# A change to a kernel

A Trainium2 kernel in Tile. Each change is traced through the code before it is run; then its result is given, and at the end why.

## The inputs

From the reference program:

~~~python
D_MODEL = 1024
BATCH = 1
SEQ = 512
DEPTH = 2
DEC_BATCH = 8
DEC_SEQ = 8
PAST_LEN = 4096
PAGE_SIZE = 128
N_MIXERS = 2
N_A = (DEPTH + 1) // 2
N_B = DEPTH // 2
A_WIDTH = 2 * D_MODEL
A_CONV = 3
B_WIDTH = 2 * D_MODEL
B_CONV = 4
B_HEADS = 4
B_DK = B_WIDTH // B_HEADS
B_DV = B_WIDTH // B_HEADS
B_CHUNK = 64
RMS_EPS = 1e-6
LN_EPS = 1e-5
kernel_name = "hybrid_shortconv_mlstm_step"
_drawn_inputs = setup_inputs
def setup_inputs(seed: int = 0) -> dict:
    key = jax.random.key(seed)
    ks = jax.random.split(key, 24)
    f32 = jnp.float32
    def nrm(k, shape, scale):
        return jax.random.normal(k, shape, f32) * scale
    ig_bias = nrm(ks[19], (N_B, B_HEADS), 0.1)
    fg_bias = jnp.linspace(3.0, 6.0, B_HEADS, dtype=f32)[None, :] + nrm(ks[20], (N_B, B_HEADS), 0.01)
    return {
        'x_prompt': nrm(ks[0], (BATCH, SEQ, D_MODEL), 1.0),
        'x_sample': nrm(ks[1], (DEC_BATCH, DEC_SEQ, D_MODEL), 1.0),
        'state_conv_a': nrm(ks[2], (N_A, DEC_BATCH, A_CONV - 1, A_WIDTH), 1.0),
        'state_conv_b': nrm(ks[3], (N_B, DEC_BATCH, B_CONV - 1, B_WIDTH), 1.0),
        'state_C': nrm(ks[4], (N_B, DEC_BATCH, B_HEADS, B_DK, B_DV), B_DK ** -0.5),
        'state_n': nrm(ks[5], (N_B, DEC_BATCH, B_HEADS, B_DK), B_DK ** -0.5),
        'state_m': nrm(ks[6], (N_B, DEC_BATCH, B_HEADS), 1.0),
        'norm_w': 1.0 + nrm(ks[7], (DEPTH, D_MODEL), 0.02),
        'final_norm_w': 1.0 + nrm(ks[8], (D_MODEL,), 0.02),
        'a_w_in': nrm(ks[9], (N_A, D_MODEL, 4 * A_WIDTH), D_MODEL ** -0.5),
        'a_conv_w': nrm(ks[10], (N_A, A_CONV, A_WIDTH), A_CONV ** -0.5),
        'a_w_out': nrm(ks[11], (N_A, A_WIDTH, D_MODEL), A_WIDTH ** -0.5),
        'b_w_in': nrm(ks[12], (N_B, D_MODEL, 2 * B_WIDTH), D_MODEL ** -0.5),
        'b_conv_w': nrm(ks[13], (N_B, B_CONV, B_WIDTH), B_CONV ** -0.5),
        'b_conv_b': nrm(ks[14], (N_B, B_WIDTH), 0.02),
        'b_w_q': nrm(ks[15], (N_B, B_WIDTH, B_HEADS * B_DK), B_WIDTH ** -0.5),
        'b_w_k': nrm(ks[16], (N_B, B_WIDTH, B_HEADS * B_DK), B_WIDTH ** -0.5),
        'b_w_v': nrm(ks[17], (N_B, B_WIDTH, B_HEADS * B_DV), B_WIDTH ** -0.5),
        'b_w_if': nrm(ks[18], (N_B, 3 * B_WIDTH, 2 * B_HEADS), (3 * B_WIDTH) ** -0.5),
        'b_b_if': jnp.concatenate([ig_bias, fg_bias], axis=-1),
        'b_skip': 1.0 + nrm(ks[21], (N_B, B_WIDTH), 0.02),
        'b_onorm_w': 1.0 + nrm(ks[22], (N_B, B_WIDTH), 0.02),
        'b_w_out': nrm(ks[23], (N_B, B_WIDTH, D_MODEL), B_WIDTH ** -0.5),
    }
def setup_inputs(seed=0):
    import zlib
    import numpy as np
    out = dict(_drawn_inputs(seed))
    spreads = {}
    factors = {}
    for name, (base, spread) in spreads.items():
        noise = np.random.default_rng([zlib.crc32(name.encode()), seed]).standard_normal(out[name].shape)
        drawn = base * np.exp(spread * noise) if base else spread * noise
        out[name] = __import__('jax').numpy.asarray(drawn.astype(out[name].dtype))
    for name, factor in factors.items():
        out[name] = (out[name] * factor).astype(out[name].dtype)
    return out
~~~

## The kernel

This version passes the check below. Parts that the changes do not touch are left out, as marked.

~~~python
from collections import deque
from contextlib import ExitStack, nullcontext
import numpy as np
import concourse.bass as bass
from concourse import mybir
F32 = mybir.dt.float32
F32R = mybir.dt.float32r
BF16 = mybir.dt.bfloat16
AF = mybir.ActivationFunctionType
ALU = mybir.AluOpType
PSUM = bass.MemoryType.PSUM
DRAM = bass.MemoryType.DRAM
P = 128
D = 1024
W = 2048
KD = D // P
NW = W // P
NH = 4
NP = 512
NS = 64
NT = NP + NS
BIG = 2.0 ** 100
KSCALE = 512.0 ** -0.5
HALVES = ((0, 256, 256), (256, 576, 512))
COLS = {}
# ... lines 26 to 31 left out
NCOL = _n
CST = {}
# ... lines 34 to 38 left out
NCST = _n
N_SLOT = 70
HT = NT // 2
PACE = 6.9
NSQ = 4
# ... lines 44 to 46 left out
LAG = 6
AHEAD = 2
FH = 2
SECOND = tuple(range(2, 16))
FI = 1
EARLY = 6.9
NEARLY = 5
SLOTS = {}
WARM = 28
KEEP = 3
def trunk(tc, io):
    nc = tc.nc
    ctx = ExitStack()
    with ctx:
        act = ctx.enter_context(tc.tile_pool(name="act", bufs=N_SLOT))
        wpool = ctx.enter_context(tc.tile_pool(name="wpool", bufs=2))
        const = ctx.enter_context(tc.tile_pool(name="const", bufs=1))
        small = ctx.enter_context(tc.tile_pool(name="small", bufs=2))
        accs = [None, None]
        bank_tag = ["blk"]
        def accumulators(name, blocks=None):
            for i in (1,) if blocks is None else (1, 0):
                if accs[i] is not None:
                    accs[i][0].close()
                    accs[i] = None
            for i in (0, 1) if blocks else (1,):
                stack = ctx.enter_context(ExitStack())
                accs[i] = stack, stack.enter_context(tc.tile_pool(name=f"{name}{i}", bufs=4, space=PSUM))
        loads = {}
        def load_buffers(tag, name, bufs=None):
            for t in ("C", "raw") if tag == "raw" else ("C",):
                if t in loads:
                    loads.pop(t)[0].close()
            stack = ctx.enter_context(ExitStack())
            loads[tag] = stack, stack.enter_context(tc.tile_pool(name=name, bufs=1)), bufs
        def load_tile(name, tag):
            uid[0] += 1
            return loads[tag][1].tile([P, 2, 512], F32, name=f"{name}{uid[0]}", tag=tag, bufs=loads[tag][2])
        dram = ctx.enter_context(tc.tile_pool(name="dram", bufs=1, space=DRAM))
        uid = [0]
        layer0 = [False]
        def X(n=NT, name="x"):
            uid[0] += 1
            if layer0[0]:
                return loads["C"][1].tile([P, n], F32, name=f"{name}{uid[0]}", tag="X", bufs=7)
            if name == "pu":
                return T(n, name=name)
            return loads["C"][1].tile([P, n], F32, name=f"{name}{uid[0]}", tag=name, bufs=3 if name == "ws" else 1)
        def T(n=NT, dt=F32, name="t"):
            uid[0] += 1
            SLOTS[f"{name}{uid[0]}"] = n
            return act.tile([P, n], dt, name=f"{name}{uid[0]}", tag="T")
        def R(n=NT, name="r"):
            return T(n, F32R, name)
        def mm(name="mm"):
            uid[0] += 1
            return accs[1][1].tile([P, 1024], F32, name=f"{name}{uid[0]}", tag="mm", bufs=2)
        def block(name="blk"):
            uid[0] += 1
            return accs[0][1].tile([P, 512], F32, name=f"{name}{uid[0]}", tag="blk", bufs=4)[:, 0:HT]
        def bank(name="b"):
            uid[0] += 1
            return accs[bank_tag[0] == "b1"][1].tile([P, 512], F32, name=f"{name}{uid[0]}", tag=bank_tag[0], bufs=4)
        def S(shape, dt=F32, name="s", bufs=2):
            uid[0] += 1
            return small.tile(shape, dt, name=f"{name}{uid[0]}", tag=name, bufs=bufs)
        def flat(acc, n=NT):
            return acc[:, 256:256 + n]
# ... lines 115 to 118 left out
        cols = const.tile([P, NCOL], F32, name="cols")
        cst = const.tile([P, NCST], F32, name="cst")
        g16 = const.tile([16, 42], F32, name="g16")
        def col(name, i=0):
            return cols[:, COLS[name] + i:COLS[name] + i + 1]
        def c(name, a=0, b=None):
            o, n = CST[name]
            return cst[:, o + a:o + (n if b is None else b)]
        last_hi, last_act = [], [None]
        def split(src, scale=None, n=NT):
            hi, lo = R(n, "hi"), R(n, "lo")
            if scale is None:
                nc.scalar.copy(hi, src)
                nc.vector.tensor_tensor(lo, src, hi.bitcast(F32), ALU.subtract)
            else:
                last_hi[:] = [nc.scalar.activation(hi, src, AF.Copy, scale=scale).ins]
                nc.vector.scalar_tensor_tensor(lo, src, scale, hi.bitcast(F32), ALU.mult, ALU.subtract)
            return hi, lo
        latest = [None]
        def later_load(**kw):
            with tc.issue_after(latest[0]):
                load(**kw)
        work = deque()
        def run(n=1):
            for _ in range(min(n, len(work))):
                work.popleft()()
        slow = deque()
        def drip():
            if slow:
                slow.popleft()()
        stream = deque()
        clock = [0.0, None]
        def tick(us):
            if clock[1] is not None:
                clock[0] += us
                while stream and clock[0] >= clock[1]:
                    clock[0] -= clock[1]
                    stream.popleft()[1]()
                    if len(stream) == 32 - NEARLY:
                        clock[1] = PACE
        def weight_tile():
            return load_tile("wr", "raw").rearrange("p a (k x) -> p (a k) x", x=P)
        def split_weights(raw, i, keep=False):
            if keep:
                hi, lo = [R(512, n).rearrange("p (k x) -> p k x", x=P) for n in ("kh", "kl")]
            else:
                uid[0] += 1
                hi = wpool.tile([P, 4, P], F32R, name=f"wh{uid[0]}", tag="hi", bufs=4)
                lo = wpool.tile([P, 4, P], F32R, name=f"wl{uid[0]}", tag="lo", bufs=4)
            last_act[0] = nc.scalar.copy(hi, raw[:, 4 * i:4 * i + 4, :]).ins
            nc.vector.tensor_tensor(lo, raw[:, 4 * i:4 * i + 4, :], hi.bitcast(F32), ALU.subtract)
            return hi, lo
        def raw_weights(chunk):
            raw = weight_tile()
            latest[0] = load(out=raw, in_=io["wts"][chunk]).ins
            return raw
        def weights(chunk, keep=False, raw=None):
            if raw is None:
                raw = raw_weights(chunk)
            return [split_weights(raw, i, keep) for i in range(2)]
        def step(acc, w, xs, k, first, last, parts=HALVES):
            hi, lo = w[k // 4]
            xh, xl = xs[k]
            for p, (a, x) in enumerate(((hi, xh), (hi, xl), (lo, xh))):
                for i, j, o in parts:
                    nc.tensor.matmul(acc[:, o:o + j - i], a[:, k % 4, :], x[:, i:j], start=(first and k == 0 and p == 0),
                                     stop=(last and k == 7 and p == 2))
        def products(acc, w, xs, first, last, pops=(), parts=HALVES, hook=None):
            fence = nullcontext
            for k in range(8):
                if hook and hook[0] == k:
                    ins = hook[1]()
                    fence = lambda: tc.issue_after(ins)
                with fence():
                    step(acc, w, xs, k, first, last, parts)
                if k in pops:
                    run()
                tick(0.735 if len(parts) == 2 else 0.36)
        def gemm(chunk0, nchunk, xs, pops=()):
            acc = mm("acc")
            for c_ in range(nchunk):
                products(acc, weights(chunk0 + c_), xs[8 * c_:8 * c_ + 8], c_ == 0, c_ == nchunk - 1, pops)
            return acc
        def parts_of(src):
            uid[0] += 1
            n = src.shape[1]
            hi, lo = [wpool.tile([P, n, P], F32R, name=f"w{t[0]}{uid[0]}", tag=t if n == 4 else t[0] + "x",
                                 bufs=4 if n == 4 else 2) for t in ("hi", "lo")]
            last_act[0] = nc.scalar.copy(hi, src).ins
            nc.vector.tensor_tensor(lo, src, hi.bitcast(F32), ALU.subtract)
            return hi, lo
        def mixed(xa, xb):
            a, b = T(name="fa"), T(name="fb")
            nc.vector.tensor_tensor(a[:, 0:HT], xa[:, 0:HT], xa[:, HT:NT], ALU.subtract)
            nc.vector.tensor_tensor(a[:, HT:NT], xb[:, HT:NT], a[:, 0:HT], ALU.add)
            nc.vector.tensor_tensor(b[:, 0:HT], xa[:, HT:NT], xb[:, HT:NT], ALU.subtract)
            nc.vector.tensor_tensor(b[:, HT:NT], xb[:, 0:HT], a[:, HT:NT], ALU.subtract)
            return split(a), split(b)
        def blocks_of(a, b, b11, xb):
            (ah, al), (bh, bl), (xh, xl) = a, b, xb
            f, g = slice(0, HT), slice(HT, NT)
            return {"t1": (ah[:, f], al[:, f]), "t2": (ah[:, g], al[:, g]), "t3": (bh[:, f], bl[:, f]),
                    "t4": (bh[:, g], bl[:, g]), "b11": b11, "b21": (xh[:, f], xl[:, f]), "b22": (xh[:, g], xl[:, g])}
        def forms(xa, xb):
            a, b = mixed(xa, xb)
            o = R(name="hl")
            nc.scalar.copy(o[:, 0:HT], xa[:, 0:HT])
            nc.vector.tensor_tensor(o[:, HT:NT], xa[:, 0:HT], o[:, 0:HT].bitcast(F32), ALU.subtract)
            return blocks_of(a, b, (o[:, 0:HT], o[:, HT:NT]), split(xb))
        ahead_of = {}
        def block_sums(r1, r2, n):
            a11, a12, a21, a22 = [r[:, i:n:2, :] for r in (r1, r2) for i in range(2)]
            s1, s2 = ([X(512, name="ws").rearrange("p (k x) -> p k x", x=P) for _ in range(2)] if n == 8 else
                      X(512, name="ws").rearrange("p (s k x) -> s p k x", s=2, x=P))
            nc.vector.tensor_tensor(s1, a21, a22, ALU.add)
            nc.vector.tensor_tensor(s2, s1, a11, ALU.add)
            return a11, a12, a21, a22, s1, s2
# ... lines 236 to 255 left out
        def block_pair(c1, c2, fs, xs, out1, out2, add, mid=None, then=None, pops=0, groups=None,
# ... lines 257 to 265 left out
            def product(bank_, block_, form, start):
                ws = [parts_of(g[block_]) for g in groups]
                for n, (w, g) in enumerate(zip(ws, fs)):
                    for j, forms_ in enumerate(g):
                        hi, lo = forms_[form]
                        for i, (a, x) in enumerate(((w[0], hi), (w[0], lo), (w[1], hi))):
                            nc.tensor.matmul(bank_, a[:, j, :], x, start=(start and n + j + i == 0),
                                             stop=(n == len(groups) - 1 and j == len(g) - 1 and i == 2), skip_group_check=True)
            def add_up(out, block_):
                for g in groups:
                    tt(g[out], g[out], g[block_], ALU.add)
# ... lines 277 to 291 left out
            product(bx, a12, "b21", False)
            if not layer0[0]:
                add_up(a21, a11)
            run(pops)
            if pops:
                drip()
            product(by, a21, "t3", False)
            if xs is None or add:
                nc.scalar.copy(p, by)
            else:
# ... lines 302 to 306 left out
            run(pops)
            mid = list(mid or ())
            for go in mid[0:2]:
                go()
# ... lines 311 to 343 left out
        def mark(w, x):
            for b in [block("mark") for _ in range(4)]:
                nc.tensor.matmul(b, w, x, start=True, stop=True)
        def plain(ba, bb, chunk, xs, start, w=()):
            w = w or weights(chunk)
            n = 4 * len(w)
            for k in range(n):
                (hi, lo), (xh, xl) = w[k // 4], xs[k]
                for i, (a, x) in enumerate(((hi, xh), (hi, xl), (lo, xh))):
                    for b, t in ((ba, 0), (bb, HT)):
                        nc.tensor.matmul(b, a[:, k % 4, :], x[:, t:t + HT], start=bool(start) and k == 0 and i == 0,
# ... lines 355 to 359 left out
        def gemm_pair(c1, c2, fs, xs, out1, out2, mid=None, then=None, pops=0):
            if (c1, c2) not in ahead_of:
                block_weights(c1, c2)
            block_pair(c1, c2, fs, xs, out1, out2, False, mid, then, pops)
        def gemm_first(c1, c2, fs, xs, out1, out2, mid, then):
            mid = [go() for go in mid]
            for c_, o in ((c1, out1), (c2, out2)):
                ba, bb = block(), block()
                plain(ba, bb, c_ + 1, xs, True)
                nc.scalar.copy(o[:, 0:HT], ba)
                nc.scalar.copy(o[:, HT:NT], bb)
            work.extend([lambda: None, *mid])
            block_pair(c1, c2, fs[0:4], None, out1, out2, True, then=then, pops=1)
        def sumsq(ssq, x, first, eng=nc.vector):
            if first:
                nc.scalar.activation(ssq, x, AF.Square)
            else:
                q = T(name="sq")
                nc.scalar.activation(q, x, AF.Square)
                eng.tensor_tensor(ssq, ssq, q, ALU.add)
        last_diag, last_sum = [], []
        def rms_columns(ssq, b, fast=False):
            n = ssq[0].shape[1] // b
            sums = bank("sums")[0:b, 0:n]
            for j, t in enumerate(ssq):
                for i in range(n):
                    last_sum[:] = [nc.tensor.matmul(sums[:, i:i + 1], t[:, b * i:b * i + b], c("ones", 0, 1), start=(i + j == 0),
                                                    stop=(i == n - 1 and j == len(ssq) - 1), skip_group_check=True).ins]
            m = S([P, 4], name="ms")[0:b, 0:n]
            nc.vector.tensor_scalar(m, sums, 1.0 / D, 1e-6, ALU.mult, ALU.add)
            r = S([P, 4], name="rs")[0:b, 0:n]
            if fast:
                nc.scalar.activation(r, sums, AF.Abs_reciprocal_sqrt, bias=col("eps")[0:b, :], scale=1.0 / D)
                t = S([P, 4], name="ts")[0:b, 0:n]
                nc.vector.scalar_tensor_tensor(t, r, -0.5, m, ALU.mult, ALU.mult)
# ... lines 395 to 399 left out
        def rms_spread(r):
            b, n = r.shape
            diag = T(b * n, name="diag")[0:b, :].rearrange("p (i t) -> p i t", t=b)
            acc = bank("rms")[:, 0:b * n]
            for i in range(n):
                last_diag[:] = [nc.vector.tensor_scalar(diag[:, i, :], ident[0:b, 0:b], r[:, i:i + 1], None, ALU.mult).ins]
                last_sum[:] = [nc.tensor.matmul(acc[:, b * i:b * i + b], c("ones")[0:b, :], diag[:, i, :],
                                                start=True, stop=True).ins]
            return acc
        def conv_steps(cv, u, ext, taps):
            n = len(taps)
            h = n - 1
            cs = cv[:, NP:NT].rearrange("p (b t) -> p b t", t=8)
            def first():
                nc.scalar.activation(cv, u, AF.Copy, scale=taps[h])
                nc.vector.tensor_copy(ext[:, :, h:h + 8], u[:, NP:NT].rearrange("p (b t) -> p b t", t=8))
            def tap(s):
                nc.vector.scalar_tensor_tensor(cv[:, s:NP], u[:, 0:NP - s], taps[h - s], cv[:, s:NP],
                                               ALU.mult, ALU.add)
                nc.vector.scalar_tensor_tensor(cs, ext[:, :, h - s:h - s + 8], taps[h - s], cs, ALU.mult, ALU.add)
            return [first] + [lambda s=s: tap(s) for s in range(1, n)]
        def conv(*args):
            for go in conv_steps(*args):
                go()
        load(out=cols, in_=io["cols"])
        half_ = const.tile([P, 8], F32, name="half")
        nc.gpsimd.memset(half_, -0.5)
        warm = const.tile([P, 256], BF16, name="warm")
        nc.vector.memset(warm, 0.0)
        def warm_up(n):
            b = bank("warm")
            for _ in range(n):
                ins = nc.tensor.matmul(b[:, 0:256], warm[:, 0:128], warm, start=True, stop=True).ins
            return ins
        accumulators("acc0", True)
        load_buffers("raw", "raw0", 4)
# ... lines 436 to 441 left out
        for k in range(KD):
            x = T(name="x")
            latest[0] = load(out=x, in_=io["xT"][k]).ins
            xs.append(x)
            if k in (0, 3):
                for c_ in range(2):
                    i = 4 * (k // 3)
                    latest[0] = load(out=raw01[c_][:, i:i + 4, :], in_=io["wts"][c_][:, i:i + 4, :]).ins
        acc01 = [mm("acc") for _ in range(2)]
        for k in range(KD):
            h1.append(split(xs[k], col("norm0", k)))
            if k in (0, 3):
                with tc.issue_after(last_hi[0]):
                    for c_ in range(2):
                        w01[c_].append(split_weights(raw01[c_], k // 3, True))
# ... lines 457 to 466 left out
        def raw_product(acc, w=None):
            if w is not None:
                products(acc, w, h1, True, True)
            raws.append(T(name="raw"))
            return nc.scalar.copy(raws[-1], flat(acc)).ins
        fs = []
        def first_blocks(j):
            for x, i in ((xs[2 * j], 2 * j), (xs[2 * j + 1], 2 * j + 1)):
                nc.vector.tensor_scalar(x, x, col("norm0", i), None, ALU.mult)
            b11 = [x[:, 0:HT] for x in h1[2 * j]]
            fs.append(blocks_of(*mixed(xs[2 * j], xs[2 * j + 1]), b11, h1[2 * j + 1]))
        raw_product(acc01[0])
        with tc.issue_after(raw_product(acc01[1])):
            w3 = weights(3)
            for k in range(NSQ, KD):
# ... lines 482 to 492 left out
        cpa = const.tile([P, NW, 2], F32, name="cpa")
# ... lines 494 to 496 left out
        for f in range(NW):
# ... lines 498 to 502 left out
            def gated(u=u, c_=cx[0], x=cx[1]):
                nc.vector.tensor_tensor(c_, c_, rb2, ALU.mult)
                nc.vector.tensor_tensor(u, x, c_, ALU.mult)
            def saved(u=u, cv=cv, f=f):
                nc.gpsimd.tensor_copy(cpa[:, f, :], u[:, NP - 2:NP])
                nc.vector.tensor_tensor(cv, cv, rb, ALU.mult)
# ... lines 509 to 512 left out
            if second:
                block_weights(4 * f + 2, 4 * f + 3)
            zb = [raw_weights(4 * f + i) for i in (2, 3)] if f and not second else None
            if f + 1 < NW:
                cx = [T(name="cx") if f < 11 else X(name="cx") for _ in range(2)]
            if f == 0:
# ... lines 519 to 525 left out
                mark(h1[0][0][:, 0:P], h1[0][0][:, 0:HT])
            elif f + 1 < NW:
                block_pair(4 * f + 4, 4 * f + 5, fs, None, *cx, False, pops=1)
            run(len(work))
            if 0 < f < NW - 2:
                block_weights(4 * f + 8, 4 * f + 9)
            def product(i):
                if f == 0:
                    return raws[i]
                acc = mm("acc")
                products(acc, weights(4 * f + i, raw=zb[i - 2]), h1, True, True)
                return flat(acc)
# ... lines 538 to 554 left out
        x1s = dram.tile([KD, P, NT], F32, name="x1s")
# ... lines 556 to 565 left out
        cpb = const.tile([P, NW, 3], F32, name="cpb")
        xcs = dram.tile([NW, P, NT], F32, name="xcs")
# ... lines 568 to 578 left out
        for f in range(NW):
# ... lines 580 to 595 left out
            if f >= 8:
                xm.append(split(u))
            elif f % 2:
                fm.append(forms(us[f - 1], u))
            cv = []
            def begin(f=f, u=u, ext_f=ext_f, cv=cv):
                cv.append(T(name="xc"))
                cv.extend(conv_steps(cv[0], u, ext_f, [col(f"cb{j}", f) for j in range(4)]))
                cv[1]()
            def end(f=f, u=u, ext=ext, cv=cv):
                nc.gpsimd.tensor_copy(cpb[:, f, :], u[:, NP - 3:NP])
                nc.scalar.activation(cv[0], cv[0], AF.Silu, bias=col("cbias", f))
                store_act(out=xcs[f], in_=cv[0])
                if f % 4 == 3:
                    store(out=io["exb_out"][f // 4], in_=ext)
                if f == NW - 1:
                    store(out=io["cpb_out"], in_=cpb)
# ... lines 613 to 619 left out
        def gates(group, tiles):
            w = S([P, P], name="wif")
            later_load(out=w, in_=io["wif"][group])
            for a, b, _ in HALVES:
                g = bank("g")
                for j in range(4):
                    nc.tensor.matmul(g[32 * j:32 * j + 32, 0:b - a], w[:, 32 * j:32 * j + 32], tiles[j][:, a:b],
                                     start=True, stop=True)
                if (a, group) == (0, 0) or (b, group) == (NT, 0):
                    nc.vector.tensor_copy(gacc[:, a:b], g[:, 0:b - a])
                else:
                    nc.vector.tensor_tensor(gacc[:, a:b], g[:, 0:b - a], gacc[:, a:b], ALU.add)
        def spread(t, dup, copy=nc.gpsimd.tensor_copy):
            for u in range(2):
                copy(
                    dup[:, 128 * u:128 * u + 128].rearrange("p (g s t) -> p g s t", g=4, s=4),
                    t[:, NP + 32 * u:NP + 32 * u + 32].rearrange("p (g t) -> p g t", t=8)
                    .unsqueeze(2).broadcast_to([P, 4, 4, 8]))
        def by_token(t, dup, scale, prompt, sample):
            pa, pb = bank("ta"), bank("tb")
            for it in range(4):
                nc.tensor.transpose(pa[:, 128 * it:128 * it + 128], t[:, 128 * it:128 * it + 128], ident)
            for u in range(2):
                nc.tensor.transpose(pb[:, 128 * u:128 * u + 128], dup[:, 128 * u:128 * u + 128], ident)
            ta, tb = T(512, name="ta"), T(256, name="tb")
            nc.scalar.activation(ta, pa, AF.Copy, scale=scale)
            nc.vector.tensor_scalar(tb, pb[:, 0:256], scale, None, ALU.mult)
            store_act(out=prompt, in_=ta.rearrange("p (i d) -> p i d", d=128))
            store(out=sample, in_=tb.rearrange("p (u d) -> p u d", d=128))
        vps = [dram.tile([P, 4, 512], F32, name=f"vps{h}") for h in range(NH)]
        kps = [dram.tile([4, P, 512], F32, name=f"kps{h}") for h in range(NH)]
        vss = [dram.tile([P, 2, 512], F32, name=f"vss{h}") for h in range(NH)]
        kss = [dram.tile([P, 2, 512], F32, name=f"kss{h}") for h in range(NH)]
# ... lines 653 to 656 left out
        def later_tile(f):
            x = T(name="x")
            later_load(out=x, in_=xcs[f])
            return x
        def mixed_load(j):
            xa, xb = later_tile(2 * j), later_tile(2 * j + 1)
            return lambda: fc.append(forms(xa, xb))
        def mixed_blocks(j):
            mixed_load(j)()
        def tokens(h, dt, v):
            dup = T(256, name="dup")
            spread(v, dup)
            s = slice(128 * dt, 128 * dt + 128)
            work.append(lambda: by_token(v, dup, 1.0, vps[h][:, :, s], vss[h][:, :, s]))
        for h in range(NH):
            vt = []
            for dt in (0, 2):
                f = 4 * h + dt
                pair = [T(name="v") for _ in range(2)]
                gemm_pair(96 + 2 * f, 98 + 2 * f, fm, xm, *pair, mid=[lambda j=j: mixed_blocks(j) for j in range(4)] if f == NW - 2 else None,
                          then=(100 + 2 * f, 102 + 2 * f) if f < NW - 2 else (176, 178))
                for i, v in enumerate(pair):
                    vt.append(v)
                    tokens(h, dt + i, v)
                if 4 <= f < 12:
                    work.extend(lambda f=8 + f - 4 + i: xc.append(split(later_tile(f))) for i in range(2))
            work.append(lambda h=h, vt=vt: gates(h, vt))
        assert not slow
        Sc, qcs = {}, {}
        FAR = (3, 0, 1)
        far = {h: [dram.tile([P, 512], F32, name=f"far{h}{i}") for i in range(3)] for h in FAR}
        nst = const.tile([P, NH, 2, 4, 4], F32, name="nst")
        def query_norm(st, dt, q):
            if dt == 0:
                st["qn"] = S([P, P], name="qn", bufs=3)
                nc.gpsimd.memset(st["qn"], 0.0)
            t = S([P, 64], name="qm")
            v = [a.rearrange("p (u g t) -> p u g t", u=2, t=8) for a in (q[:, NP:NT], t)]
            o = st["qn"].rearrange("p (g x) -> p g x", x=32)
            nc.gpsimd.tensor_tensor(v[1], v[0], nst[:, st["h"], :, dt, :].unsqueeze(3).broadcast_to([P, 2, 4, 8]), ALU.mult)
            for u in range(2):
                d = o[:, :, 8 * u:8 * u + 8]
                if dt:
                    nc.gpsimd.tensor_tensor(d, d, v[1][:, u], ALU.add)
                else:
                    nc.gpsimd.tensor_copy(d, v[1][:, u])
        later_load(out=nst.rearrange("p h u d g -> p (h u d g)"), in_=io["nst"])
        def unit(h, u, dt):
            uid[0] += 1
            halves = []
            for i in range(2):
                t = load_tile("c", "C")
                later_load(out=t, in_=io["cs"][(h * 2 + u) * 4 + dt][:, 2 * i:2 * i + 2])
                halves.append(t)
            return halves
        def query_state(st, ct, i):
            u, dt = divmod(i, 4)
            if i == 0:
                st["q"] = bank("qa")
            for g in (2, 3, 0, 1):
                nc.tensor.matmul(st["q"][32 * g:32 * g + 32, :],
                                 st["qp"][dt // 2][:, dt % 2, 128 * u + 32 * g:128 * u + 32 * g + 32],
                                 ct[g // 2][:, g % 2, :], start=(i == 0), stop=(i == 7))
            if i == 7:
                pn = bank("qn")
                nc.tensor.matmul(pn[:, 0:1], st["qn"], c("ones", 0, 1), start=True, stop=True)
                qc = T(513, name="qc")
                nc.scalar.copy(qc[:, 0:512], st["q"])
                nc.vector.tensor_copy(qc[:, 512:513], pn[:, 0:1])
                qcs[st["h"]] = qc
        def scores(st, dt):
            if dt == 0:
                st["s"] = [bank("s") for _ in range(3)]
            sb = st["s"]
            kh, kl = split(st["kt"][dt][:, 0:NP], n=NP)
            qh, ql = split(st["qt"][dt][:, 0:NP], n=NP)
            for p, (a, b) in enumerate(((kh, qh), (kh, ql), (kl, qh))):
                ends = dict(start=(dt == 0 and p == 0), stop=(dt == 3 and p == 2))
                nc.tensor.matmul(sb[0], a[:, 0:128], b[:, 0:512], **ends)
                nc.tensor.matmul(sb[1][:, 0:384], a[:, 128:256], b[:, 128:512], **ends)
                nc.tensor.matmul(sb[2][:, 0:256], a[:, 256:384], b[:, 256:512], **ends)
                nc.tensor.matmul(sb[1][:, 384:512], a[:, 384:512], b[:, 384:512], start=False, stop=ends["stop"],
                                 skip_group_check=True)
        def sample_scores(st, u):
            sb = st["s"]
            for dt in range(4):
                nc.tensor.matmul(sb[2][:, 256 + 128 * u:384 + 128 * u],
                                 st["kd"][dt // 2][:, 256 * (dt % 2) + 128 * u:256 * (dt % 2) + 128 * u + 128],
                                 st["qp"][dt // 2][:, dt % 2, 128 * u:128 * u + 128], start=(dt == 0), stop=(dt == 3))
            if u == 1:
                ss = [T(512, name="S") for _ in range(3)]
                nc.scalar.activation(ss[0], sb[0], AF.Copy, scale=KSCALE)
                nc.vector.tensor_scalar(ss[1], sb[1], KSCALE, None, ALU.mult)
                nc.scalar.activation(ss[2], sb[2], AF.Copy, scale=KSCALE)
                if st["h"] in far:
                    for t, d in zip(ss, far[st["h"]]):
                        store(out=d, in_=t)
                else:
                    Sc[st["h"]] = ss
        def second_norm(ms):
            for m in ms:
                nc.vector.scalar_tensor_tensor(xs[m], xs[m], col("norm1", m), rb, ALU.mult, ALU.mult)
                h2.append(split(xs[m]))
        h2 = []
        met = [(h, i) for h in FAR for i in range(8)]
        waiting = []
        def meet(h, i):
            query_state(heads[h], waiting.pop(), i)
            n = met.index((h, i)) + 1
            if n < len(met):
                waiting.append(unit(met[n][0], *divmod(met[n][1], 4)))
        heads = [dict(h=h, kt=[], qt=[], kd=[], qp=[]) for h in range(NH)]
        order = [4 * h + dt for h in (3, 0, 1, 2) for dt in range(4)]
        for h in (3, 0, 1, 2):
            st = heads[h]
            for dt in range(4):
                f = 4 * h + dt
                k, q = T(name="k"), T(name="q")
                def next_stage():
                    for m in range(KD):
                        x = T(name="x")
                        load(out=x, in_=x1s[m])
                        xs.append(x)
                    run(len(work))
                    second_norm(range(KD))
                if (h, dt) == (2, 3):
                    xs = []
                then = next(((128 + 4 * g, 130 + 4 * g, True) for i, g in enumerate(order) if i and order[i - 1] == f), None)
                if (h, dt) == (3, 0):
                    gemm_first(128 + 4 * f, 130 + 4 * f, fc, xc, k, q, [lambda j=j: mixed_load(j) for j in (4, 5)], then)
# ... lines 787 to 821 left out
        def z_tile(pops=()):
            f = sum(len(x) for x in zs.values())
            acc = gemm(192 + f, 1, h2, pops)
            z = T(name="z")
            if table:
                silu(z, flat(acc))
            else:
                nc.scalar.copy(z, flat(acc))
            zs[f // 4].append(z)
        table, last_silu, raw_z = [], [], []
        def silu(out, src):
            with tc.issue_after(table[0]):
                last_silu[:] = [nc.scalar.activation(out, src, AF.Silu).ins]
        def silu_table():
            with tc.issue_after(last_exp[0].ins):
                table.append(nc.scalar.preload_act_table_set("silu_and_others").ins)
            raw_z.extend(t for h in range(NH) for t in zs[h])
        keep = T(name="keep")
        load(out=keep[0:16, :], in_=io["keep"])
        G = {}
        def bt(ap):
            return ap.rearrange("p (b t) -> p b t", t=8)
        def gt(ap):
            return ap.rearrange("p (g t) -> p g t", t=8)
# ... lines 846 to 850 left out
        Rs, Rp, pick = R(name="Rs"), R(128, name="Rp"), const.tile([48, 16], F32R, name="pick")
# ... lines 852 to 855 left out
        def gate_rows():
# ... lines 857 to 873 left out
            for b in range(8):
                s = slice(NP + 8 * b, NP + 8 * b + 8)
                nc.vector.tensor_tensor_scan(M[:, s], lf[:, s], ig[:, s], g16[:, 2 + b:3 + b], ALU.add, ALU.max)
            store(out=io["m_out"], in_=M)
# ... lines 878 to 889 left out
            for u in range(2):
                tok = slice(32 * u, 32 * u + 32)
                def perm(row):
                    return bs[row:row + 16, 0:128].rearrange("p (g x) -> p g x", x=32)[:, :, 8 * u:8 * u + 8]
                def dupd(row):
                    return bs[row:row + 16, 128 + 128 * u:256 + 128 * u].rearrange("p (g s t) -> p g s t", g=4, s=4)
# ... lines 896 to 927 left out
        def decay_scores(h, t):
            eye = masks[:, 0:128]
            def onehot(r):
                return pick[:, r:r + 1].broadcast_to([48, P])
# ... lines 932 to 939 left out
            if t == 2:
                for u in range(2):
                    s = slice(256 + 128 * u, 384 + 128 * u)
                    nc.tensor.matmul(d[:, s], eye, masks[:, s], start=True, stop=False)
                    nc.tensor.matmul(d[:, s], onehot(4 * h), Rp[0:48, :], start=False, stop=True)
                    last_exp[:] = [nc.scalar.activation(e[:, s], d[:, s], AF.Exp, bias=G["s"][:, 1 + u, 4 * h:4 * h + 1])]
            if h not in Sc:
                Sc[h] = fetched.pop(("S", h))
            nc.vector.tensor_tensor(Sc[h][t], Sc[h][t], e, ALU.mult)
        seln = const.tile([P, 4], F32R, name="seln")
        with tc.issue_after(last_q):
            nc.scalar.copy(seln, c("seln"))
        def stack(src, scale, lows, out):
            hi = R(512, "sth")[:, 0:src.shape[1]]
            if scale is not None:
                nc.scalar.activation(src, src, AF.Copy, scale=scale)
            nc.scalar.copy(hi, src)
            nc.vector.scalar_tensor_tensor(out, hi.bitcast(F32), lows, src, ALU.mult, ALU.add)
        fetched = {}
        def fetch(name, *srcs, n=512):
            fetched[name] = []
            for src in srcs:
                t = T(n, name="ld")
                load(out=t, in_=src)
                fetched[name].append(t)
        def fetch_values(h):
            fetch(("v", h), *[vps[h][:, jt, :] for jt in range(4)])
        def fetch_stack(h):
            fetch(("vs", h), *[vss[h][:, u, :] for u in range(2)])
        def value_stack(h):
            st = heads[h]
            st["vst"] = []
            for raw in fetched.pop(("vs", h)):
                o = R(514, "vst")
                stack(raw, None, c("v_low"), o[:, 0:512])
                nc.scalar.copy(o[:, 512:514], c("v_one"))
                st["vst"].append(o)
        def key_stack(h, u):
            st = heads[h]
            raw, = fetched.pop(("ks", h, u))
            o = R(512, "kst")
            stack(raw, G["s"][:, 1 + u, 32 + 4 * h:33 + 4 * h], c("k_low"), o)
            pn = bank("pn")
            for dt in range(4):
                nc.tensor.matmul(pn[:, 4 * dt:4 * dt + 4], o[:, 128 * dt:128 * dt + 128], seln, start=True, stop=True)
            t = S([P, 4, 4], name="ns")
            nc.gpsimd.tensor_tensor(t, nst[:, h, u], G["dec"][:, 8 * h + 4 * u:8 * h + 4 * u + 4].unsqueeze(1)
                                    .broadcast_to([P, 4, 4]), ALU.mult)
            nc.vector.tensor_tensor(nst[:, h, u], pn[:, 0:16].rearrange("p (d g) -> p d g", g=4), t, ALU.add)
            st[u] = o
        ORDER = (2, 0, 1, 3)
        units = [(h, u, dt) for h in ORDER for u in range(2) for dt in range(4)]
        held = {}
        behind = []
        def load_unit(n):
            if n < len(units):
                h, u, dt = units[n]
                held[n] = []
                for i in range(2):
                    uid[0] += 1
                    t = load_tile("c", "C")
                    later_load(out=t, in_=io["cs"][(h * 2 + u) * 4 + dt][:, 2 * i:2 * i + 2])
                    held[n].append(t)
        def store_unit(after=None):
            while behind:
                n, cts = behind.pop(0)
                h, u, dt = units[n]
                for i, t in enumerate(cts):
                    ins = store(out=io["cs_out"][(h * 2 + u) * 4 + dt][:, 2 * i:2 * i + 2], in_=t).ins
                    if after is not None:
                        tc.add_manual_dep(ins, after.name, mybir.DependencyInfo(mybir.DependencyClass.NoSync,
                                                                                mybir.DependencyReason.DATA))
        def update(n):
            h, u, dt = units[n]
            st = heads[h]
            if "vst" not in st:
                value_stack(h)
            if u not in st:
                key_stack(h, u)
            m = n // 4 + 1
            j = (ORDER[m // 2], m % 2) if m < 8 else None
            if dt == 0 and j:
                fetch(("ks", *j), kss[j[0]][:, j[1], :])
                if j[1] == 0 and "vst" not in heads[j[0]] and ("vs", j[0]) not in fetched:
                    fetch_stack(j[0])
            if dt == 3 and j:
                key_stack(*j)
            cts = held.pop(n)
            if h == 2:
                query_state(st, cts, 4 * u + dt)
            load_unit(n + 1)
            kst, vst, dec = st[u], st["vst"][u], G["dec"]
            o = 8 * h + 4 * u
            rs = [bank("r") for _ in range(4)]
            for r in rs:
                nc.vector.memset(r[:, 0:1], 0.0)
            for g in (3, 2, 1, 0):
                s = slice(32 * g, 32 * g + 32)
                nc.tensor.matmul(rs[g], kst[s, 128 * dt:128 * dt + 128], vst[s, 0:512], start=True, stop=True)
            for g in (3, 2, 1, 0):
                ct = cts[g // 2][:, g % 2, :]
                ins = nc.vector.scalar_tensor_tensor(ct, ct, dec[:, o + g:o + g + 1], rs[g], ALU.mult, ALU.add).ins
                if g == 3:
                    store_unit(ins)
            behind.append((n, cts))
            if n == len(units) - 1:
                store_unit()
        stream.extend((units[n][0], lambda n=n: update(n)) for n in range(len(units)))
        def finish(h):
            while any(x[0] == h for x in stream):
                stream.popleft()[1]()
        def prep_values(h, jt):
            t = fetched[("v", h)][jt]
            a, b = R(514, "vh"), R(512, "vl")
            nc.scalar.copy(a[:, 0:512], t)
            nc.scalar.copy(a[:, 512:514], c("ones", 0, 2))
            nc.vector.tensor_tensor(b, t, a[:, 0:512].bitcast(F32), ALU.subtract)
            heads[h].setdefault("v", []).append((a, b))
        def prep_scores(h, t):
            st = heads[h]
            if t < 3:
                n = (512, 512, 256)[t]
                st.setdefault("p", []).append(split(Sc[h][t][:, 0:n], n=n))
            else:
                st["pst"] = R(256, "pst")
                stack(Sc[h][2][:, 256:512], None, c("k_low"), st["pst"])
        def preps(h):
            work.extend(lambda jt=jt: prep_values(h, jt) for jt in range(4))
            work.extend(lambda t=t: prep_scores(h, t) for t in range(4))
            work.append(lambda: "vst" in heads[h] or value_stack(h))
        def weighted_keys(h, dt):
            t, = fetched.pop(("k", h, dt))
            hi, lo = R(512, "hi"), R(512, "lo")
            for i in range(4):
                s, w = slice(128 * i, 128 * i + 128), G["cols"][:, 64 + 4 * h + 81 * i:65 + 4 * h + 81 * i]
                nc.scalar.activation(hi[:, s], t[:, s], AF.Copy, scale=w)
                nc.vector.scalar_tensor_tensor(lo[:, s], t[:, s], w, hi[:, s].bitcast(F32), ALU.mult, ALU.subtract)
            heads[h][("kw", dt)] = hi, lo
        def wide(acc, w3, vs, first, last):
            (wh, wl), (vh, vl) = w3, vs
            for p, (w, b) in enumerate(((wh, vh), (wl, vh), (wh, vl))):
                n = 258 if p < 2 else 256
                ends = dict(start=(first and p == 0), stop=(last and p == 2))
                nc.tensor.matmul(acc[:, 256:512], w, b[:, 0:256], **ends)
                nc.tensor.matmul(acc[:, 512:512 + n], w, b[:, 256:256 + n], skip_group_check=True, **ends)
        def numerators(h, it):
            st = heads[h]
            nums = st.setdefault("nums", [])
            acc = mm("num")
            for jt in range(it + 1):
                t, o = ((0, 0), (1, 0), (2, 0), (1, 384))[jt]
                o += 128 * (it - jt)
                wide(acc, [x[:, o:o + 128] for x in st["p"][t]], st["v"][jt], jt == 0, jt == it)
                tick(0.7)
            t = T(514, name="num")
            nc.scalar.copy(t, flat(acc, 514))
            nums.append(t)
        def sample_numerators(h):
            st = heads[h]
            qc = qcs[h]
            if "vst" not in st:
                value_stack(h)
            nc.vector.tensor_scalar(qc, qc, G["s"][:, 0, 64 + 4 * h:65 + 4 * h], None, ALU.mult)
            acc = mm("num")
            for u in range(2):
                w, v = st["pst"][:, 128 * u:128 * u + 128], st["vst"][u]
                nc.tensor.matmul(acc[:, 256:512], w, v[:, 0:256], start=(u == 0), stop=(u == 1))
                nc.tensor.matmul(acc[:, 512:770], w, v[:, 256:514], start=(u == 0), stop=(u == 1))
            nc.vector.tensor_tensor(qc, flat(acc, 513), qc, ALU.add)
            st["nums"].append(qc)
        def head_norm(h):
            nums = heads[h]["nums"]
# ... lines 1112 to 1162 left out
        def split_out(f):
            y2[f] = split(y2[f])
        def final_state(h, dt):
            st = heads[h]
            acc = mm("cp")
            for jt in range(4):
                wide(acc, [x[:, 128 * jt:128 * jt + 128] for x in st[("kw", dt)]], st["v"][jt], jt == 0, jt == 3)
                tick(0.7)
            t = T(514, name="cp")
            nc.scalar.copy(t, flat(acc, 514))
            store_act(out=io["cp_out"][4 * h + dt], in_=t)
        def fetch_keys(h, dt):
            fetch(("k", h, dt), kps[h][dt])
        x2 = []
        def fetch_x(m):
            fetch(("x1", m), x1s[m], n=NT)
        def first_half(m, pops=()):
            if m + 1 < KD:
                fetch_x(m + 1)
            x, = fetched.pop(("x1", m))
            acc = mm("acc")
            products(acc, weights(208 + 2 * m), y2[0:8], True, True, pops)
            nc.vector.tensor_tensor(x, flat(acc), x, ALU.add)
            x2.append(x)
        with tc.issue_after(last_q):
            nc.scalar.preload_act_table_set("natural_log_exp_and_others")
        run(len(work))
# ... lines 1190 to 1197 left out
        st = heads[2]
# ... lines 1199 to 1211 left out
        def decays(h):
            work.extend(lambda t=t: decay_scores(h, t) for t in range(3))
# ... lines 1214 to 1220 left out
        for h in range(NH):
# ... lines 1222 to 1232 left out
            if h in (0, 3):
                sample_numerators(h)
                head_norm(h)
            if h < 3 and "vst" not in heads[h + 1] and ("vs", h + 1) not in fetched:
                fetch_stack(h + 1)
            if h == 0:
# ... lines 1239 to 1274 left out
            if h == 2:
                work.append(lambda: "vst" in heads[3] or value_stack(3))
                work.extend(lambda f=f: split_out(f) for f in range(8, 12))
                fetch_x(0)
# ... lines 1279 to 1287 left out
        run(len(work))
        with tc.issue_after(last_silu[0]):
            nc.scalar.preload_act_table_set("abs_reciprocal_sqrt_and_small")
        cuts = [slice(0, 320), slice(320, NT)]
        ssq = T(name="ssq")
        sq = [None, None]
        def second_half(m, w, parts, hook=None):
            acc = mm("acc")
            products(acc, w, y2[8:16], True, True, parts=[(cuts[i].start, cuts[i].stop, 512 * i) for i in parts],
                     hook=hook)
            for i in parts:
                x = x2[m][:, cuts[i]]
                n = x.shape[1]
                nc.vector.tensor_tensor(x, acc[:, 512 * i:512 * i + n], x, ALU.add)
                sq[i] = ssq[:, cuts[i]] if m == 0 else T(n, name="sq")
                nc.scalar.activation(sq[i], x, AF.Square)
                if 0 < m < KD - 1:
                    nc.vector.tensor_tensor(ssq[:, cuts[i]], ssq[:, cuts[i]], sq[i], ALU.add)
        spread = [None, None]
        def columns(i):
            spread[i] = rms_columns([ssq[:, cuts[i]], sq[i]], (80, 128)[i], True)
            return last_sum[0]
        def row(i):
            spread[i] = rms_spread(spread[i])
            return last_sum[0]
# ... lines 1313 to 1326 left out
        def ahead(m):
            while len(wk) < min(m + AHEAD, KD):
                wk.append(weights(209 + 2 * len(wk), keep=len(wk) >= KD - KEEP))
            return wk[m]
# ... lines 1331 to 1335 left out
        for i in range(KEEP):
            with tc.issue_after(last_sum[0]) if i else nullcontext():
                second_half(KD - KEEP + i, wk[KD - KEEP + i], (1,), hook={0: (H0, lambda: columns(0)), 1: (H1, lambda: row(0))}.get(i))
            if i == 1:
                final(0)
        columns(1)
        with tc.issue_after(last_sum[0]):
            warm_up(WARM2)
        row(1)
# ... lines 1345 to 1348 left out
    def put(name, a):
        o, n = CST[name]
        cst[:, o:o + n] = a
# ... lines 1352 to 1377 left out
def _chunks(w):
    k, m = w.shape
    return w.reshape(k // D, KD, P, m // P, P).transpose(3, 0, 2, 1, 4)
def _arrays(a):
# ... lines 1382 to 1387 left out
    wts = np.concatenate([t.reshape(-1, P, KD, P) for t in (
        ain, _chunks(f["a_w_out"][0]), bin_[:NW], _chunks(f["b_w_v"][0]), kq, bin_[NW:], _chunks(f["b_w_out"][0]))], 0)
    blk = [c for c in range(8, 64) if c % 4 < 2 or c // 4 in SECOND]
    wts[blk] = wts[blk][:, :, [0, 2, 4, 6, 1, 3, 5, 7]]
    cols = np.zeros((P, NCOL), np.float32)
    def put(name, v):
        v = v.reshape(-1, P).T
        cols[:, COLS[name]:COLS[name] + v.shape[1]] = v
# ... lines 1396 to 1406 left out
    def ext(st):
        n = st.shape[1]
        e = np.zeros((4, P, 4, 8, 8 + n), np.float32)
        e[..., :n] = st.reshape(8, n, 4, 4, P).transpose(2, 4, 3, 0, 1)
        return e.reshape(4, P, -1)
# ... lines 1412 to 1422 left out
    ns = f["state_n"][0].reshape(2, 4, 4, 4, P).transpose(4, 2, 0, 3, 1)
# ... lines 1424 to 1428 left out
_OUTS = {
# ... lines 1430 to 1432 left out
def _results(r):
# ... lines 1434 to 1436 left out
    C = r["cs_out"].reshape(4, 2, 4, P, 4, 512).transpose(1, 4, 0, 2, 3, 5).reshape(8, NH, 512, 512)
# ... lines 1438 to 1448 left out
def kernel(**inputs):
# ... lines 1450 to 1455 left out
    for n, a in arrays.items():
        args[n] = nc.dram_tensor(n, a.shape, mybir.dt.from_np(a.dtype), kind="ExternalInput").ap()
    for n, s in _OUTS.items():
        args[n] = nc.dram_tensor(n, s, F32, kind="ExternalOutput").ap()
    with tile.TileContext(nc, schedule_with_timeline_sim=True) as tc:
        trunk(tc, args)
    r = run_bass_kernel_spmd(nc, [arrays], core_ids=[0])
    return _results(r.results[0])
~~~

## The check

Each version is built for the chip and then run in the instruction-level simulator with its race detector on. The run must end, and the outputs must be finite and agree with the reference within bounds. A version can fail by a data race, a semaphore race, a deadlock, NaN or inf, wrong values, a read of memory that it has not written, or a refusal by the build. The simulator fills memory that was never written with NaN and refuses most reads of bytes that still belong to an earlier tile. Tile gives a tile its slot at its first write; tiles of one tag take their slots in the order in which the code first writes them, while other ready work may be reordered; a deadlock over slots is found when the kernel is built.

## Change 1, to the kernel above

~~~diff
--- before.py
+++ after.py
@@ -1009,6 +1009,7 @@
                     if after is not None:
                         tc.add_manual_dep(ins, after.name, mybir.DependencyInfo(mybir.DependencyClass.NoSync,
                                                                                 mybir.DependencyReason.DATA))
+        last_bank = []
         def update(n):
             h, u, dt = units[n]
             st = heads[h]
@@ -1032,14 +1033,18 @@
             o = 8 * h + 4 * u
             rs = [bank("r") for _ in range(4)]
             for r in rs:
-                nc.vector.memset(r[:, 0:1], 0.0)
-            for g in (3, 2, 1, 0):
-                s = slice(32 * g, 32 * g + 32)
-                nc.tensor.matmul(rs[g], kst[s, 128 * dt:128 * dt + 128], vst[s, 0:512], start=True, stop=True)
-            for g in (3, 2, 1, 0):
+                with tc.issue_after(last_bank[0]) if last_bank else nullcontext():
+                    last_bank[:] = [nc.vector.memset(r[:, 0:1], 0.0).ins]
+            with tc.high_priority():
+                for g, r in enumerate(rs):
+                    s = slice(32 * g, 32 * g + 32)
+                    mul = nc.tensor.matmul(r, kst[s, 128 * dt:128 * dt + 128], vst[s, 0:512], start=True, stop=True).ins
+                    tc.add_manual_dep(mul, last_bank[0].name, mybir.DependencyInfo(mybir.DependencyClass.Sync,
+                                                                              mybir.DependencyReason.DATA))
+            for g in range(4):
                 ct = cts[g // 2][:, g % 2, :]
                 ins = nc.vector.scalar_tensor_tensor(ct, ct, dec[:, o + g:o + g + 1], rs[g], ALU.mult, ALU.add).ins
-                if g == 3:
+                if g == 0:
                     store_unit(ins)
             behind.append((n, cts))
             if n == len(units) - 1:
~~~

### Trace

1. The diff, in order.
 - `last_bank = []`: a new Python list beside `update`, holding one instruction.
 - Memset loop: each `nc.vector.memset(r[:, 0:1], 0.0)` is queued behind the previous memset by `tc.issue_after`, also across units. It touches PSUM tiles `rs[0..3]` of the bank tag.
 - Matmul loop: the order changes from g = 3,2,1,0 to 0,1,2,3, inside `tc.high_priority()`. Each matmul gets a Sync edge to `last_bank[0]`.
 - Update loop: the `scalar_tensor_tensor` order becomes 0,1,2,3.
 - `store_unit(ins)` moves from the g == 3 instruction to the g == 0 instruction, still the first of the loop.

2. The list and the memset chain. At `update(0)` the list is empty, so the first memset takes `nullcontext()`. The second goes behind the first, the third behind the second, the fourth behind the third. At `update(1)` the first goes behind the fourth of `update(0)`; at `update(31)` the same holds with the fourth of `update(30)`. Every edge points to an earlier VectorE instruction, and tiles of one tag are first written in code order anyway. The chain alone contains no cycle. After the loop `last_bank[0]` is the memset of `rs[3]`.

3. Operands and indices of the matmuls. For g = 0 the slice is partitions 0 to 31, for g = 3 it is 96 to 127. The operands are `kst[s, 128*dt:128*dt+128]` and `vst[s, 0:512]`, and the output is a whole [128, 512] fp32 tile, 2 KiB per partition, one bank. `enumerate(rs)` pairs g with `rs[g]`, as before. Different row tiles write different PSUM tiles, which satisfies the Trainium skill's PSUM page: row tiles must not access the same bank at once. The reversal changes no value, because the four products and four 512-column slices of `ct` are independent.

4. The store move. `behind` holds unit n-1 when `store_unit(ins)` runs; the edge only delays the store behind one instruction of unit n. The stored tiles belong to unit n-1, and `behind.append((n, cts))` comes later. With g = 0 being the first of the loop, the same position in the code is kept. This closes.

5. The Sync edge: which instructions wait for what? The earlier call `tc.add_manual_dep(ins, after.name, ...)` makes the store follow `after`, so here each `mul` follows the memset of `rs[3]`. Before the change, the matmul into `rs[g]` waited for no memset but its own, through the overlap on column 0. Now the matmul into `rs[0]` also needs the memset of `rs[3]`. The question is whether all four tiles can hold slots before any matmul has run.

6. Slots. `bank` gives `tag=bank_tag[0], bufs=4`, from the pool chosen by the tag. Under either value of `bank_tag[0]` the tag has four slots. Four `rs` tiles fit only if no other tile of that tag is live at the time.

7. Who else holds a slot in `update`? `ORDER = (2, 0, 1, 3)`, so units 0 to 7 have h = 2, and `stream` is filled in that order and popped from the left, both in `tick` and in `finish`. For h == 2 the line `query_state(st, cts, 4 * u + dt)` runs before `rs` is made. At i == 0 it does `st["q"] = bank("qa")`, same function and so same tag as the `rs` of that unit. Its matmuls write with `start=(i == 0), stop=(i == 7)`, and its only reader is `nc.scalar.copy(qc[:, 0:512], st["q"])` under `if i == 7`. The accumulator therefore stays live from unit 0 until unit 7: later matmuls of units 1 to 7 write it, and the copy reads it. A tile's release depends on all its accessors.

8. `update(0)` by hand with four slots.
 - `qa` is first written by the query matmul: one slot taken, three left at best.
 - `key_stack` may have taken a `pn` tile earlier; its reader is the add into `nst`, which does not need `rs`, so that slot returns.
 - Memset of `rs[0]`: second slot. `rs[1]`: third. `rs[2]`: fourth.
 - Memset of `rs[3]`: no slot is free. It needs the release of `qa`, `rs[0]`, `rs[1]` or `rs[2]`.
 - `qa` cannot go before i == 7, which is unit 7. Its last matmuls come from `update(7)`, seven units later in the code.
 - `rs[0]` goes after its `scalar_tensor_tensor`, which reads what the matmul into `rs[0]` wrote; that matmul waits for the memset of `rs[3]`. The same holds for `rs[1]` and `rs[2]`.
 So memset `rs[3]` → slot → update of `rs[0..2]` → matmul → memset `rs[3]` is a closed cycle.

9. Did the earlier code have the same cycle? Its first listed matmul was g = 3, which also needs `rs[3]`. But the matmuls for g = 2, 1, 0 had no edge to that memset, nor did their updates to the g = 3 update. As other ready work may be reordered, those three could run, release a slot, and let the memset of `rs[3]` proceed. Three slots were enough then. The new edge removes exactly that freedom.

10. Can anything else open the cycle? `tc.high_priority()` alters preference, not dependencies; an instruction that is not ready cannot be preferred into running. Taking the reading of `add_manual_dep` in the other direction, the memset of `rs[3]` would wait for the matmul into `rs[3]`, which itself overwrites the memset's column: a cycle as well. A change of `bank_tag` in unseen lines does not help, since `qa` and the `rs` of unit 0 are requested in one call, and both tags have four slots.

11. Units 8 to 31 have no `qa` from `update`, so four `rs` tiles would fit there once other banks are drained; the failure is met at unit 0 and need not wait for them. No data race is found: each `rs` read follows its matmul through the tracked dependency.

12. Weighing. The reorder, the memset chain and the moved store close. The Sync edge to the last memset demands five simultaneously live tiles in a four-slot tag while head 2 accumulates `qa`. This holds on every schedule. The forecast is a slot deadlock, found when the kernel is built.

Verdict before the run: it deadlocks (chance of passing: 4 in 100).

### Result

The version deadlocked.

~~~text
DeadlockException: Deadlock detected!
Tile c2288_16136 (needed by I-16137, InstDMACopy from kernel.py::140) is waiting for a slot of tag 'C' of pool 'states2' (bufs=6); all of that tag's slots are held by c2164_15445, c2166_15447, c2240_15877, c2242_15879, c2266_16021, c2268_16023.
Tile r2246_15884 (needed by I-15888, InstMemset from kernel.py::1037) is waiting for a slot of tag 'b1' of pool 'acc21' (bufs=4); all of that tag's slots are held by qa2238_15872, r2243_15881, r2244_15882, r2245_15883.
Tile ns2533_17402 (needed by I-17403, InstTensorTensor from kernel.py::986) is waiting for a slot of tag 'ns' of pool 'small' (bufs=2); all of that tag's slots are held by ns2328_16332, ns2438_16913.
Tile wh2412_16767 (needed by I-16769, InstTensorCopy from kernel.py::168) is waiting for a slot of tag 'hi' of pool 'wpool' (bufs=4); all of that tag's slots are held by wh2321_16289, wh2322_16293, wh2381_16621, wh2382_16625.
Tile wr2521_17334 (needed by I-17335, InstDMACopy from kernel.py::173) is waiting for a slot of tag 'raw' of pool 'raw2' (bufs=2); all of that tag's slots are held by wr2411_16765, wr2500_17231.
If the tiles on a line above must be live at the same time, raise bufs= for their tag or give some of them another tag.
  line 1465, in kernel: with tile.TileContext(nc, schedule_with_timeline_sim=True) as tc:
~~~

## Trying a fix

Step 8 found it: memset I-15888 at line 1037 needs r2246 in 'b1' (bufs=4), held by qa2238, r2243, r2244 and r2245, which the Sync edge keeps. Pairing the edges frees slots before rs[3] and keeps matmuls grouped; a fifth bank lacks support in the printed code.

~~~diff
--- before.py
+++ after.py
@@ -1033,12 +1033,14 @@
             o = 8 * h + 4 * u
             rs = [bank("r") for _ in range(4)]
+            cleared = []
             for r in rs:
                 with tc.issue_after(last_bank[0]) if last_bank else nullcontext():
                     last_bank[:] = [nc.vector.memset(r[:, 0:1], 0.0).ins]
+                cleared.append(last_bank[0])
             with tc.high_priority():
                 for g, r in enumerate(rs):
                     s = slice(32 * g, 32 * g + 32)
                     mul = nc.tensor.matmul(r, kst[s, 128 * dt:128 * dt + 128], vst[s, 0:512], start=True, stop=True).ins
-                    tc.add_manual_dep(mul, last_bank[0].name, mybir.DependencyInfo(mybir.DependencyClass.Sync,
+                    tc.add_manual_dep(mul, cleared[g | 1].name, mybir.DependencyInfo(mybir.DependencyClass.Sync,
                                                                               mybir.DependencyReason.DATA))
             for g in range(4):
~~~

Matmuls 0 and 1 now wait only for the memset of rs[1], so with qa live their updates return two slots and rs[3] can be cleared before matmuls 2 and 3. A pair needs two slots; three long-lived 'b1' tiles in left-out code would still block it. The tracked order of each tile is unchanged. The raised priority and an ordering fault hidden by the deadlock are the remaining risks, and they look small. Chance of passing: 84 in 100.

The patched version passed the check.

Of the four holders, the Sync edge keeps only r2243, r2244 and r2245: `qa2238` stays until the matmuls and the copy at `i == 7`, with or without the edge. The run confirms that both pairs of matmuls find slots; the patched version was not run on a chip. The patch cures the fault, keeping the chain, the priority and paired edges but giving up one wait for all four. "wait only for the memset of rs[1]" is too narrow: matmul 0 also follows its own memset, and both need `kst` and `vst`. Dropping the edge would also open this cycle, as each matmul already follows its own memset; that version was not run.

## Why change 1 failed

The deciding rule is Tile's release rule: a slot returns only after all accessors of its tile, so a wait that holds those accessors back also holds the slot. The message shows who waits and who holds the slots, not why. Before the change, each matmul depended on no memset but that of its own tile, so the slots left beside the query accumulator could rotate among the four `rs` tiles.

On a chip. The build stops while the instructions are being ordered, so no program exists and nothing reaches a chip.

The trace in hindsight. Steps 7 and 8 decided it.

Step 10's aside on the reverse reading holds as a conditional, since the matmul into `rs[3]` must follow the memset of the column that it overwrites. It is not needed: the message shows that memset waiting for a slot, which fits `mul` after the memset.

Step 12's "found when the kernel is built" is confirmed. The result settles which tag was in use, 'b1', left open in step 6. It also bears out that unit 0 stalls: `update` makes a `qa` only at `i == 0` of head 2, and the names run on from `qa2238` through the `C` tiles of `load_unit(n + 1)` to the `rs` tiles, so those belong to the same call.

The patched version leaves `qa` live across the units and passes, which bears out step 9: with an update free to run before the memset of `rs[3]`, the four slots suffice.

To carry over. When an added dependency makes a group of consumers wait for the last of several tiles' first writes, count all tiles of that tag live at that moment, including an accumulator held across iterations, against `bufs`.
